# A change to a kernel

A Trainium2 kernel in raw Bass. Each change is traced through the code before it is run; then its result is given, and at the end why.

## The inputs

From the reference program:

~~~python
D_MODEL = 1024
BATCH = 1
SEQ = 256
DEPTH = 1
CHUNK = 64
HEAD_DIM = 64
N_RWKV_HEADS = 8
N_FOX_HEADS = 8
D_RWKV = N_RWKV_HEADS * HEAD_DIM
D_FOX = N_FOX_HEADS * HEAD_DIM
D_MIX = D_RWKV + D_FOX
DECAY_LORA = 64
AAA_LORA = 64
GATE_LORA = 128
R_OFF = 0
K_OFF = D_RWKV
V_OFF = 2 * D_RWKV
WD_OFF = 3 * D_RWKV
AD_OFF = WD_OFF + DECAY_LORA
GD_OFF = AD_OFF + AAA_LORA
RWKV_COLS = GD_OFF + GATE_LORA
FOX_COLS = 4 * D_FOX + N_FOX_HEADS
D_IN = RWKV_COLS + FOX_COLS
Q_BLOCK = 128
N_EXPERTS = 32
TOP_K = 4
D_EXPERT = D_MODEL
SWIGLU_ALPHA = 1.702
SWIGLU_LIMIT = 7.0
EXPERT_BLOCK = 256
NORM_EPS = 1e-6
GN_EPS = 64e-5
N_MOD = 6
kernel_name = 'hybrid_rwkv7_fox_moe_adaln_block'
_drawn_inputs = setup_inputs
def setup_inputs(seed: int = 0):
    key = jax.random.key(seed)
    ks = jax.random.split(key, 32)
    f32 = jnp.float32
    L = DEPTH
    nrm = lambda k, shape, s: jax.random.normal(k, shape, f32) * s
    gain = lambda k, shape: 1.0 + 0.05 * jax.random.normal(k, shape, f32)
    return {
        'x': nrm(ks[0], (BATCH, SEQ, D_MODEL), 1.0),
        'c': nrm(ks[1], (BATCH, D_MODEL), 1.0),
        'w_ada': nrm(ks[2], (L, D_MODEL, N_MOD * D_MODEL), D_MODEL ** -0.5),
        'b_ada': nrm(ks[3], (L, N_MOD * D_MODEL), 0.02),
        'norm1_g': gain(ks[4], (L, D_MODEL)),
        'w_in': nrm(ks[5], (L, D_MODEL, D_IN), D_MODEL ** -0.5),
        'mu_shift': jax.random.uniform(ks[6], (L, RWKV_COLS), f32),
        'w0': jax.random.uniform(ks[7], (L, D_RWKV), f32, -6.0, -1.0),
        'w2': nrm(ks[8], (L, DECAY_LORA, D_RWKV), 0.5 * DECAY_LORA ** -0.5),
        'a0': nrm(ks[9], (L, D_RWKV), 0.5),
        'a2': nrm(ks[10], (L, AAA_LORA, D_RWKV), AAA_LORA ** -0.5),
        'g2': nrm(ks[11], (L, GATE_LORA, D_RWKV), GATE_LORA ** -0.5),
        'k_k': 0.85 + nrm(ks[12], (L, D_RWKV), 0.05),
        'k_a': gain(ks[13], (L, D_RWKV)),
        'r_k': nrm(ks[14], (L, N_RWKV_HEADS, HEAD_DIM), 0.1),
        'gn_w': gain(ks[15], (L, D_RWKV)),
        'gn_b': nrm(ks[16], (L, D_RWKV), 0.02),
        'b_f': jax.random.uniform(ks[17], (L, N_FOX_HEADS), f32, 1.0, 5.0),
        'q_norm_g': gain(ks[18], (L, HEAD_DIM)),
        'k_norm_g': gain(ks[19], (L, HEAD_DIM)),
        'o_norm_g': gain(ks[20], (L, HEAD_DIM)),
        'w_out': nrm(ks[21], (L, D_MIX, D_MODEL), D_MIX ** -0.5),
        'norm2_g': gain(ks[22], (L, D_MODEL)),
        'w_router': nrm(ks[23], (L, D_MODEL, N_EXPERTS), D_MODEL ** -0.5),
        'b_router': nrm(ks[24], (L, N_EXPERTS), 0.01),
        'w_gate_up': nrm(ks[25], (L, N_EXPERTS, D_MODEL, 2 * D_EXPERT), D_MODEL ** -0.5),
        'b_gate_up': nrm(ks[26], (L, N_EXPERTS, 2 * D_EXPERT), 0.02),
        'w_down': nrm(ks[27], (L, N_EXPERTS, D_EXPERT, D_MODEL), D_EXPERT ** -0.5),
        'b_down': nrm(ks[28], (L, N_EXPERTS, D_MODEL), 0.02),
        'final_g': gain(ks[29], (D_MODEL,)),
    }
def setup_inputs(seed=0):
    import zlib
    import numpy as np
    out = dict(_drawn_inputs(seed))
    spreads = {}
    factors = {'gn_w': 2.972,
     'gn_b': 4.077,
     'q_norm_g': 4.365,
     'k_norm_g': 4.3,
     'b_router': 3.106,
     'b_gate_up': 6.822,
     'b_down': 8.0}
    for name, (base, spread) in spreads.items():
        noise = np.random.default_rng([zlib.crc32(name.encode()), seed]).standard_normal(out[name].shape)
        drawn = base * np.exp(spread * noise) if base else spread * noise
        out[name] = jnp.asarray(drawn.astype(out[name].dtype))
    for name, factor in factors.items():
        out[name] = (out[name] * factor).astype(out[name].dtype)
    return out
~~~

## The kernel

This version passes the check below. Parts that the changes do not touch are left out, as marked.

~~~python
import concourse.bass as bass
from concourse import mybir
from contextlib import ExitStack
F32 = mybir.dt.float32
F32R = mybir.dt.float32r
I32 = mybir.dt.int32
I8 = mybir.dt.int8
U32 = mybir.dt.uint32
ALU = mybir.AluOpType
ACT = mybir.ActivationFunctionType
AX = mybir.AxisListType
P = 128
D = 1024
KT = D // P
T = 256
TT = T // P
# ... lines 17 to 19 left out
NC = 512
# ... lines 21 to 23 left out
NE = 32
TOPK = 4
CT = 4
# ... lines 27 to 32 left out
NADA = 6 * D // NC
NROWS = NADA - 4
# ... lines 35 to 57 left out
def build(nc, x, c, w_ada, b_ada, norm1_g, w_in, mu_shift, w0, w2, a0, a2, g2, k_k, k_a, r_k, gn_w,
          gn_b, b_f, q_norm_g, k_norm_g, o_norm_g, w_out, norm2_g, w_router, b_router, w_gate_up,
          b_gate_up, w_down, b_down, final_g, out, dbg=None):
    ctx = ExitStack()
    with ctx:
        sems = {}
        def S(name):
            if name not in sems:
                sems[name] = ctx.enter_context(nc.semaphore(name))
            return sems[name]
# ... lines 68 to 79 left out
        both = Region((nc.sbuf_base + 63) // 64 * 64)
        raw = both("raw", [P, RING, KT, NC])
        ident = both("ident", [P, P])
# ... lines 83 to 89 left out
        shT = both("shT", [P, 2, CT])
# ... lines 91 to 93 left out
        xT = moe("xT", [P, 2, CT, CAP])
# ... lines 95 to 97 left out
        gatehot = moe("gatehot", [P, TT, CT, CAP])
# ... lines 99 to 103 left out
        evg = place("evg", [P, NC], F32, base + 16 * SLOT + SLOT // 2)[0]
# ... lines 105 to 109 left out
        dn2 = [place(f"dn2_{u}", [P, 2 * D], F32, base + n * SLOT)[0] for u, n in enumerate((19, 21, 25))]
        def at_slot(n, name, shape, dt=F32, off=0):
            return place(name, shape, dt, base + n * SLOT + off)[0]
# ... lines 113 to 116 left out
        x_sb = at_slot(4, "x_sb", [P, TT, D])
# ... lines 118 to 127 left out
        loraa = at_slot(16, "loraa", [P, 2, T], off=2048)
# ... lines 129 to 131 left out
        pr = at_slot(17, "pr", [P, 2, 3 * P])
        nBb = at_slot(17, "nBb", [P, NF, P], off=2048)
        e_b = at_slot(18, "e_b", [P, NF, T])
# ... lines 135 to 140 stand in the diff
        g_f = at_slot(19, "g_f", [P, NF, T])
        lora_w = at_slot(20, "lora_w", [P, NC])
        g2_sb = at_slot(20, "g2_sb", [P, NC], off=2048)
        bonus = at_slot(20, "bonus", [P, NF, T])
        first4 = at_slot(21, "first4", [P, NC])
        kinv = at_slot(21, "kinv", [P, T])
        R0 = at_slot(21, "R0", [P, NF, P])
        nBbt = at_slot(21, "nBbt", [P, NC], off=2048)
# ... lines 149 to 151 left out
        Kb = at_slot(24, "Kb", [P, NF, P], off=2048)
        prT = at_slot(24, "prT", [P, 2, 3 * P])
        Vt = at_slot(4, "Vt", [P, TT, NC])
        MV0 = at_slot(5, "MV0", [P, NC])
        MVA = at_slot(10, "MVA", [P, NH, 2, HD])
        Kbt = at_slot(5, "Kbt", [P, NC], off=2048)
# ... lines 158 to 164 left out
        oinv = at_slot(11, "oinv", [P, T], off=2048)
        yinv = at_slot(11, "yinv", [P, T], off=3072)
        ring_at = (nc.sbuf_base + 63) // 64 * 64
        LR = place("LR", [P, NU, 4, P], F32, ring_at + 4 * KT * NC * 4)[0]
        t_at = ring_at + SRING * KT * NC * 4
# ... lines 170 to 186 left out
        csw = tail("csw", [P, KT, CAP + NROWS - 1])
        sumsel = tail("sumsel", [P, NROWS])
        rowv = at_slot(16, "rowv", [NROW, P])
        xsq = at_slot(8, "xsq", [P, TT, D])
# ... lines 191 to 199 left out
        mid4 = tail("mid4", [P, NC])
        TMA = at_slot(0, "TMA", [P, NH, 2, HD])
        TMV0 = at_slot(2, "TMV0", [P, NC], off=2048)
# ... lines 203 to 207 left out
        x1 = at_slot(4, "x1", [P, TT, D])
        gate1 = at_slot(6, "gate1", [P, D])
        shrow = at_slot(9, "shrow", [KT, P])
        scale2 = at_slot(8, "scale2", [P, D])
# ... lines 212 to 218 stand in the diff
        brt = rt("brt", [P, NE])
        logits = rt("logits", [P, TT, NE])
# ... lines 221 to 238 left out
        biasT = at_slot(16, "biasT", [P, NE, 4, 4])
        xtmp = at_slot(23, "xtmp", [P, TT, NC])
        isum = rt("isum", [P, 1])
# ... lines 242 to 247 left out
        x1q = at_slot(16, "x1q", [P, D])
        gate2 = at_slot(8, "gate2", [P, D])
        yo = at_slot(4, "yo", [P, TT, D])
        yq = at_slot(6, "yq", [P, D])
        ss3 = at_slot(7, "ss3", [P, 4])
        rs3 = at_slot(7, "rs3", [P, 2], off=64)
        mod_d = nc.dram_tensor("mod_rows", [4 * D], F32, kind="Internal").ap()
        cum_d = nc.dram_tensor("cum_rows", [NH * T], F32, kind="Internal").ap()
        bank = [ctx.enter_context(nc.psum_tensor(f"bank{i}", [P, NC], F32)) for i in range(8)]
# ... lines 257 to 264 left out
        where = {u: n for n, u in enumerate(stream)}
# ... lines 266 to 269 left out
        place_of = {m: n for n, m in enumerate(ORDER)}
        def used(n):
# ... lines 272 to 274 left out
            return {'ada': (S("ada_used"), j + 1), 'out': (S("wo_mm"), 3 + j)}[kind]
# ... lines 276 to 281 left out
        def gu_src(e, u):
            return gu_view[bass.ds(e, 1), :, u:u + 1, :].rearrange("e p k n -> (e p) (k n)")
        def dn_src(e, u):
# ... lines 285 to 291 stand in the diff
        def dn_slab(u, p):
            return dn2[u][:, :] if p and u < 3 else ring_half(8 + u)
        def dn_in(u, p):
            return S(f"dn_loaded{u}_{p}" if u < 3 else "dn_loaded3")
        def load_gu(sp, e, u, p):
            sp.dma_start(gu_slab(u, p), gu_src(e, u)).then_inc(S(f"gu_loaded{u}_{p}"), 16)
        def load_dn(sp, e, u, p):
            sp.dma_start(dn_slab(u, p), dn_src(e, u)).then_inc(dn_in(u, p), 16)
        last = raw[:, RING_ORDER[0], :, :].rearrange("p k n -> p (k n)")
        fg = last[:, 3 * D:4 * D]
        def pairs(b, at=0):
            first = at + b // 2 * 2 * P + b % 2
            return slice(first, first + 2 * P - 1, 2)
        def halves(half):
            return slice(half * HD, half * HD + HD), slice((1 - half) * HD, (1 - half) * HD + HD)
        def tile_of(h):
            return h // 2, slice(HD * (h % 2), HD * (h % 2) + HD)
# ... lines 309 to 312 left out
        def _(sp):
            sp.dma_start(x_sb[:, :, :], x[0].rearrange("(t p) n -> p t n", p=P)).then_inc(S("x_in"), 16)
            for n, (kind, j) in enumerate(stream):
                if n >= SRING:
                    sp.wait_ge(*used(n - SRING))
                if n == 2:
                    sp.wait_ge(S("rows_in"), 16 * NROWDMA)
                src = {'ada': w_ada, 'in': w_in, 'out': w_out}[kind][0]
                w = min(NC, src.shape[1] - j * NC)
                sp.dma_start(raw[:, slot_of(n), :, 0:w], wview(src)[:, :, j * NC:j * NC + w])\
                  .then_inc(S(f"w_loaded{n % SRING}"), 16)
            ring_free = {1: used(NS - 3), 3: (S("tx_mm"), 3), 4: (S("y_mm"), 3), 5: (S("y_mm"), 3)}
            for cc in range(KT):
                sp.wait_ge(*ring_free[RING_ORDER[cc // 2]])
                load_gu(sp, 0, cc, 0)
# ... lines 328 to 343 stand in the diff
                for u in range(KT):
                    sp.wait_ge(*gu_done(before, u))
                    load_gu(sp, e + 1, u, p)
            def next_dn(e, before, p):
                for u in range(3):
                    sp.wait_ge(*dn_done(before, u))
                    load_dn(sp, e, u, p)
            before = sp.value_load(last_item[0:1, 0:1], min_val=0, max_val=NI)
            next_gu(1, before, 0)
            with sp.Fori(1, NE // 2 - 1) as q:
                for p in range(2):
                    e = 2 * q + p
                    before = sp.value_load(last_item[0:1, bass.ds(e - 2, 1)], min_val=0, max_val=NI)
                    next_dn(e, before, p)
                    before = sp.value_load(last_item[0:1, bass.ds(e - 1, 1)], min_val=0, max_val=NI)
                    next_gu(e, before, 1 - p)
            before = sp.value_load(last_item[0:1, NE - 4:NE - 3], min_val=0, max_val=NI)
            next_dn(NE - 2, before, 0)
            before = sp.value_load(last_item[0:1, NE - 3:NE - 2], min_val=0, max_val=NI)
            next_gu(NE - 2, before, 1)
            next_dn(NE - 1, before, 1)
            before = sp.value_load(last_item[0:1, NE - 2:NE - 1], min_val=0, max_val=NI)
            sp.wait_ge(*gu_done(before, 1))
            sp.dma_start(fg, final_g.partition_broadcast(P)).then_inc(S("end_in"), 16)
            for n in range(2 * TT):
                t, cols = n // 2, slice(n % 2 * NC, (n % 2 + 1) * NC)
                sp.wait_ge(S("out_ready"), n + 1)
                sp.dma_start(out[0, t * P:(t + 1) * P, cols], yo[:, t, cols]).then_inc(S("out_done"), 16)
            sp.wait_ge(S("out_done"), 16 * 2 * TT)
        @block.gpsimd
        def _(pool):
# ... lines 375 to 383 left out
            step(g.memset(ident[:, :], 0.0))
            keep(ident[:, :], [[-1, P]], 0, 1, ALU.not_equal, 1.0)
# ... lines 386 to 395 left out
            for half in range(2):
                rows = slice(half * HD, half * HD + HD)
                step(g.tensor_copy(hsum[:, half:half + 1], blk[:, half * HD:half * HD + 1]))
                step(g.tensor_copy(identd[rows, :], ident[rows, rows]))
            step(g.memset(hsum[:, 2:CAP], 0.0))
            step(g.tensor_scalar(center[:, :], blk[:, :], -1.0 / HD, None, ALU.mult))
            g.tensor_tensor(center[:, :], center[:, :], ident[:, :], ALU.add).then_inc(S("consts"), 1)
            step(g.memset(lev[:, :, :], 0))
            step(g.memset(levT[:, :, :], 0))
            for n, m in enumerate(LEVELS):
# ... lines 406 to 411 left out
            for half in range(2):
                rows = slice(half * HD, half * HD + HD)
# ... lines 414 to 425 left out
            for part in range(4):
                hs = slice(2 * part, 2 * part + 2)
                mask = causal[:, :].unsqueeze(1).to_broadcast([P, 2, P])
                step(g.tensor_tensor(cumm[:, hs, :], cumb[:, hs, 0:P], mask, ALU.add))
                g.tensor_tensor(cumb[:, hs, P:T], cumb[:, hs, P:T], mask, ALU.add).then_inc(S("tiles_ready"), 1)
                pool.wait_ge(S("tiles_ready"), part + 1)
            pool.wait_ge(S("p_mm"), INT)
            g.memset(TF[HD:P, :, 0:HD], 0.0).then_inc(S("tiles_ready"), 1)
            pool.wait_ge(S("tiles_ready"), 5)
# ... lines 435 to 438 left out
            pool.dma_start(wr[:, :, :], wview(w_router[0])).then_inc(S("late2_in"), 16)
            pool.wait_ge(S("mod_out"), 16)
            for n, t in enumerate((gate1, scale2)):
                row = (0, 2)[n]
                pool.dma_start(t[:, :], mod_d[row * D:(row + 1) * D].partition_broadcast(P))\
                    .then_inc(S("late_in"), 16)
            for q in range(CT):
                pool.dma_start(bdn[q * NE:(q + 1) * NE, :], b_down[0]).then_inc(S("late2_in"), 16)
            pool.dma_start(brt[:, :], b_router[0].partition_broadcast(P)).then_inc(S("late2_in"), 16)
            pool.dma_start(shrow[:, :], mod_d[D:2 * D].rearrange("(r p) -> r p", p=P)).then_inc(S("late_in"), 16)
            pool.dma_start(shcol[:, :], mod_d[D:2 * D].rearrange("(p k) -> p k", p=P)).then_inc(S("late_in"), 16)
# ... lines 450 to 456 stand in the diff
                   allow_small_or_imprecise_dtypes=True).then_inc(S("consts"), 1)
            step(g.iota(least[:, :], pattern=[[CAP, MAXB]], base=0, channel_multiplier=0,
# ... lines 459 to 462 left out
            def weigh(i):
# ... lines 464 to 467 left out
                for t in range(TT):
                    ins = g.tensor_tensor(gatehot[:, t, :, :], onehot[:, t, :].unsqueeze(1).to_broadcast([P, CT, CAP]),
                                          gates[:, t, bass.ds(e_i, 1)].unsqueeze(2).to_broadcast([P, CT, CAP]),
# ... lines 471 to 474 left out
            pool.wait_ge(S("moe_free"), 1)
# ... lines 476 to 479 left out
        def _(act_e):
            a = nc.scalar
            nrows = 0
            for name, src in (('c', c[0]), ('norm1_g', norm1_g[0]), ('mu_shift', mu_shift[0]), ('w0', w0[0]),
                              ('a0', a0[0]), ('k_k', k_k[0]), ('k_a', k_a[0]), ('gn_w', gn_w[0]),
                              ('gn_b', gn_b[0]), ('b_ada', b_ada[0, 0:2 * D])):
# ... lines 486 to 510 left out
            act_e.wait_ge(S("ada_used"), 4)
            a.activation(first4[:, :], bank[4][:, :], ACT.Copy).then_inc(S("quarters_ready"), 1)
# ... lines 513 to 570 left out
            act_e.wait_ge(S("ada_used"), 8)
            a.activation(mid4[:, :], bank[4][:, :], ACT.Copy).then_inc(S("quarters_ready"), 1)
            act_e.wait_ge(S("tm_src"), 3)
            act_e.dma_start(brows[:, :], b_ada[0, 2 * D:].rearrange("(r n) -> r n", n=NC)).then_inc(S("brows_in"), 16)
            def take_tm(n):
# ... lines 576 to 579 left out
                a.activation(dst, src, ACT.Copy).then_inc(S("tm_ev"), 1)
# ... lines 581 to 589 left out
            for cc in range(TT):
                act_e.wait_ge(S("mv_mm"), cc + 1)
                dst = MVA[:, :, 0, :] if cc else MV0[:, :].rearrange("p (h v) -> p h v", h=NH)
                a.activation(dst, bank[2 + cc][:, :].rearrange("p (h v) -> p h v", h=NH), ACT.Copy).then_inc(S("mv_ev"), 1)
            take_tile(23)
            root(qkinv, 2 * T, 2)
            def take_x(s):
# ... lines 597 to 599 left out
                rows = slice(0, P) if s < STEPS - 2 else slice(0, HD)
                a.activation(XT_[rows, s % 2, :], bank[4][rows, :], ACT.Copy).then_inc(S("x_ev"), 1)
# ... lines 602 to 613 left out
            def soften(h):
                act_e.wait_ge(S("smax"), h + 1)
                for t in range(TT):
                    cols = slice(0, P) if t == 0 else slice(P, 3 * P)
# ... lines 618 to 620 left out
            def take_prT(h):
# ... lines 622 to 624 left out
                a.activation(prT[:, h % 2, :], bank[5][:, 0:3 * P], ACT.Copy).then_inc(S("prT_ready"), 1)
            for h in range(4):
                soften(h)
                take_x(8 + h)
# ... lines 629 to 635 stand in the diff
                                          (TMA[:, 4:8, :, :].rearrange("p h a v -> p (h a v)"), 7))):
                act_e.wait_ge(S("tx_mm"), n + 1)
                a.activation(dst, bank[b][:, :], ACT.Copy).then_inc(S("tx_ev"), 1)
# ... lines 639 to 641 left out
            a.activation(Z1[:, :, :], bank[4][:, 0:T].rearrange("p (m v) -> p m v", m=NF), ACT.Copy)\
             .then_inc(S("z_ev"), 1)
            for t in range(2):
                act_e.wait_ge(S("y_mm"), 2 + t)
                a.activation(yT[:, 2 * t:2 * t + 2, :], bank[(7, 4)[t]][:, :].rearrange("p (m t) -> p m t", m=2),
                             ACT.Copy).then_inc(S("yT_ready"), 1)
            take_prT(5)
            soften(6)
            for t in range(2):
# ... lines 651 to 656 stand in the diff
            act_e.wait_ge(S("mrows_ready"), 1)
            act_e.dma_start(mod_d.rearrange("(r n) -> r n", n=NC), mrows[:, :]).then_inc(S("mod_out"), 16)
# ... lines 659 to 666 left out
            def take_h2(t, n):
                act_e.wait_ge(S("h2_T"), 2 * t + n + 1)
                a.activation(h2T[:, 4 * n:4 * n + 4, t * P:(t + 1) * P],
                             bank[(0, 1, 0, 1)[2 * t + n]][:, :].rearrange("p (k t) -> p k t", k=4), ACT.Copy)\
# ... lines 671 to 674 left out
            act_e.wait_ge(S("x1_ready"), 2)
# ... lines 676 to 680 left out
            def scale_rows(t):
# ... lines 682 to 684 left out
                a.activation(h2[:, t, :], h2[:, t, :], ACT.Copy, scale=rs2[:, t:t + 1]).then_inc(S("h2_ready"), 1)
            act_e.wait_ge(S("x1_ready"), 3)
            a.activation(x1q[:, 0:NC], x1[:, 1, 0:NC], ACT.Square, accum_out=ss2[:, 1:2]).then_inc(S("ss_ready"), 1)
# ... lines 688 to 690 left out
            act_e.wait_ge(S("x1_ready"), 4)
            a.activation(x1q[:, NC:D], x1[:, 1, NC:D], ACT.Square, accum_out=ss2[:, 2:3]).then_inc(S("ss_ready"), 1)
            act_e.wait_ge(S("ms_ready"), 3)
            a.activation(rs2[:, 1:2], ss2[:, 1:2], ACT.Sqrt).then_inc(S("rms_ready"), 1)
# ... lines 695 to 701 stand in the diff
            i.then_inc(S("tiles_ready"), 1)
            act_e.wait_ge(S("gT_mm"), 1)
            a.activation(gT[:, :], bank[3][:, 0:T], ACT.Copy).then_inc(S("gT_ready"), 1)
            def take_gu(i):
                act_e.wait_ge(S("gu_mm"), 8 * i + 8)
                act_e.wait_ge(S("turned"), i + 1)
                a.activation(evg[:, :], bank[0][:, :], ACT.Copy).then_inc(S("gu_ev"), 1)
            def take_xg(i):
                act_e.wait_ge(S("xg_mm"), i + 1)
                a.activation(xg[:, :], bank[3][:, 0:NQ], ACT.Copy).then_inc(S("xg_ready"), 1)
            def take_scat(i):
# ... lines 713 to 715 left out
                a.activation(scat[:, :], bank[3][:, T:2 * T], ACT.Copy).then_inc(S("scat_ready"), 1)
# ... lines 717 to 724 left out
            def last_slab(e, after):
                act_e.wait_ge(S("dn_mm"), 4 * after)
                load_dn(act_e, e + 1, 3, 0)
            act_e.wait_ge(S("moe_free"), 1)
# ... lines 729 to 731 left out
            a.activation(sig[:, 0, 0, 0:1], ident[:, 0:1], ACT.Silu)
# ... lines 733 to 748 left out
            a.activation(spare[:, :], ident[:, 0:1], ACT.Sqrt)
            act_e.wait_ge(S("scattered"), after + 1)
            def square(n):
                t, cols = n // 2, slice(n % 2 * NC, (n % 2 + 1) * NC)
# ... lines 753 to 764 left out
        def _(dve):
# ... lines 766 to 771 left out
            def ts(out_, in_, s1, s2, op0, op1=None):
                return v.tensor_scalar(out_, in_, s1, s2, op0, op1) if op1 is not None \
                    else v.tensor_scalar(out_, in_, s1, None, op0)
# ... lines 775 to 783 left out
            ts(ss[:, :], ss[:, :], 1.0 / D, NORM_EPS, ALU.mult, ALU.add).then_inc(S("ms_ready"), 1)
            dve.wait_ge(S("rms_ready"), 1)
            step(v.reciprocal(rs[:, :], rs[:, :]))
            for t in range(TT):
                ts(x_sb[:, t, :], x_sb[:, t, :], rs[:, t:t + 1], None, ALU.mult).then_inc(S("xn_ready"), 1)
            dve.wait_ge(S("csig"), 1)
            dve.wait_ge(S("consts"), 2)
            tt(csw[:, :, NROWS - 1], csil[:, :], colof('c', 0, 8), ALU.mult).then_inc(S("csw_ready"), 1)
# ... lines 792 to 794 left out
            v.tensor_copy(hback[:, :].rearrange("p (h c) -> p h c", h=2),
                          sumsel[:, 0:2].unsqueeze(2).to_broadcast([P, 2, HD])).then_inc(S("hback_ready"), 1)
# ... lines 797 to 856 left out
            ts(kinv[:, :], bank[2][:, 0:T], 1e-24, None, ALU.max).then_inc(S("hms"), 1)
# ... lines 858 to 913 left out
            ts(qkinv[:, :], bank[5][:, :], 1.0 / HD, NORM_EPS, ALU.mult, ALU.add).then_inc(S("hms"), 1)
# ... lines 915 to 951 left out
            def weigh(h):
# ... lines 953 to 957 left out
                dve.wait_ge(S("tiles_ready"), h // 2 + 1)
# ... lines 959 to 963 left out
                ts(rmax[:, h % 2, :], rmax[:, h % 2, :], -1.0, None, ALU.mult).then_inc(S("smax"), 1)
# ... lines 965 to 1002 left out
            ts(yinv[:, :], bank[6][:, 0:T], 1.0 / HD, GN_EPS, ALU.mult, ALU.add).then_inc(S("hms"), 1)
# ... lines 1004 to 1012 left out
            for t in range(2):
                dve.wait_ge(S("osq"), t + 1)
                tt(mix_f[:, 2 * t:2 * t + 2, :], pairs_of(2 + t), pf[:, 12 + 2 * t:14 + 2 * t, :], ALU.mult)\
                    .then_inc(S("mixf_ready"), 1)
            dve.wait_ge(S("sums_mm"), 17)
            ts(oinv[:, :], bank[5][:, 0:T], 1.0 / HD, NORM_EPS, ALU.mult, ALU.add).then_inc(S("hms"), 1)
            inverse(oinv, T, 4)
            dve.wait_ge(S("mixf_ready"), 2)
# ... lines 1021 to 1023 left out
            i.then_inc(S("mixf_ready"), 1)
# ... lines 1025 to 1031 left out
            def add_router_rows(n):
                t, j = n // 2, n % 2
                cols = slice(j * NC, (j + 1) * NC)
                dve.wait_ge(S("wo_mm"), n + 1)
# ... lines 1036 to 1038 left out
            def add_mix(n):
                t, j = n // 2, n % 2
                cols = slice(j * NC, (j + 1) * NC)
                step(tt(xtmp[:, 1, :], bank[WO_BANK[n]][:, :], gate1[:, cols], ALU.mult))
                tt(x1[:, t, cols], x1[:, t, cols], xtmp[:, 1, :], ALU.add).then_inc(S("x1_ready"), 1)
# ... lines 1044 to 1046 left out
            add_router_rows(2)
            dve.wait_ge(S("ss_ready"), TT + 1)
            ts(ss2[:, 0:1], ss2[:, 0:1], 1.0 / D, NORM_EPS, ALU.mult, ALU.add).then_inc(S("ms_ready"), 1)
# ... lines 1050 to 1056 stand in the diff
            dve.wait_ge(S("x1_ready"), 4)
            v.memset(evy[:, :], 0.0).then_inc(S("turned"), 1)
            v.memset(scat[:, :], 0.0).then_inc(S("scat_ready"), 1)
            dve.wait_ge(S("ss_ready"), TT + 2)
            step(ts(ss2[:, 1:2], ss2[:, 1:2], 1.0 / D, NORM_EPS, ALU.mult, ALU.add))
# ... lines 1062 to 1066 left out
            stt(ss2[:, 1:2], ss2[:, 2:3], 1.0 / D, ss2[:, 1:2], ALU.mult, ALU.add).then_inc(S("ms_ready"), 1)
# ... lines 1068 to 1087 left out
            v.tensor_reduce(sel[:, :, :], gk[:, :, :, :].rearrange("p t k e -> p t e k"), AX.X, ALU.add)\
                .then_inc(S("sel_ready"), 1)
# ... lines 1090 to 1097 left out
            v.tensor_reduce(gates[:, :, :], gk[:, :, :, :].rearrange("p t k e -> p t e k"), AX.X, ALU.add)\
                .then_inc(S("sel_ready"), 1)
            v.memset(bias_i[:, :, :], 0.0).then_inc(S("moe_free"), 1)
            dve.wait_ge(S("rank_mm"), 1)
# ... lines 1102 to 1106 left out
            step(stt(pos[:, :, :], bexc[:, :].unsqueeze(1).to_broadcast([P, TT, NE]), float(CAP),
                     bank[2][:, 0:TT * NE].rearrange("p (t e) -> p t e", t=TT), ALU.mult, ALU.add))
            step(stt(pos[:, :, :], pos[:, :, :], 1.0, sel[:, :, :], ALU.add, ALU.mult))
            for t in range(TT):
                i = ts(onehot[:, t, :], slots[:, :], pos[:, t, 0:1], None, ALU.is_equal)
            i.then_inc(S("onehot_ready"), 1)
            def take_xT(i):
                dve.wait_ge(S("xT_mm"), i + 1)
                tt(xT[:, :, :, :].rearrange("p b q c -> p (b q) c"),
                   bank[3][:, 0:T].rearrange("p (b q c) -> p (b q) c", b=2, q=CT),
                   shT[:, :, :].rearrange("p b q -> p (b q)").unsqueeze(2).to_broadcast([P, 2 * CT, CAP]), ALU.add)\
                    .then_inc(S("xT_ready"), 1)
            step(ts(icmp[:, :], binc[:, :], iota_p[:, 0:1], None, ALU.is_le))
            step(v.tensor_reduce(isum[:, :], icmp[:, :], AX.X, ALU.add))
            ts(isum[:, :], isum[:, :], float(NE - 1), None, ALU.min).then_inc(S("sel_ready"), 1)
            ts(last_item[:, :], binc[0:1, :], -1.0, None, ALU.add).then_inc(S("items_ready"), 1)
            ts(n_items[:, :], binc[0:1, NE - 1:NE].to_broadcast([1, 2]), float(-NE), None, ALU.add).then_inc(S("items_ready"), 1)
            v.memset(first_item[:, 0:1], 0).then_inc(S("items_ready"), 1)
            v.tensor_copy(first_item[:, 1:NE + 1], binc[0:1, :]).then_inc(S("items_ready"), 1)
# ... lines 1126 to 1132 stand in the diff
            dve.wait_ge(S("rank_mm"), 2)
            v.tensor_copy(items[:, :], bank[2][0:1, 3 * P:3 * P + NI + 3]).then_inc(S("items_ready"), 1)
            dve.wait_ge(S("items_ready"), 5)
            dve.wait_ge(S("biasT_ready"), 1)
            dve.wait_ge(S("tiles_ready"), 7)
# ... lines 1138 to 1146 left out
            def select(i):
                e_i = dve.value_load(items[0:1, bass.ds(i + 1, 1)], min_val=0, max_val=NE - 1)
                for t in range(TT):
                    ins = ts(onehot[:, t, :], slots[:, :], pos[:, t, bass.ds(e_i, 1)], None, ALU.is_equal)
                ins.then_inc(S("onehot_ready"), 1)
            def pick_tokens(i, body):
                body.step("slots", ts(slots[:, :], slots[:, :], float(CAP), None, ALU.add))
# ... lines 1154 to 1157 left out
            def pick_bias(i, body):
                e = dve.value_load(items[0:1, bass.ds(i + 1, 1)], min_val=0, max_val=NE - 1)
                body.step("bias", v.tensor_copy(bias_i[:, :, :].rearrange("p b j -> p (b j)"),
                                                biasT[:, bass.ds(e, 1), :, :].rearrange("p e b j -> p (e b j)")))
            turned = bank[2][:, :].rearrange("p (b j c) -> p b j c", b=4, j=4)
            def join(i, body):
# ... lines 1164 to 1168 left out
                ts(gated[:, :, :, :], gated[:, :, :, :], LIMIT, None, ALU.min).then_inc(S("gate_ready"), 1)
                tt(ups[:, :, :, :], turned[:, :, 2:4, :],
                   bias_i[:, :, 2:4].unsqueeze(3).to_broadcast([P, 4, 2, CAP]), ALU.add).then_inc(S("tr_ev"), 1)
            def act(i, body):
                dve.wait_ge(S("tr_ev"), i + 2)
                body.step("clip", ts(ups[:, :, :, :], ups[:, :, :, :], 1.0 - LIMIT, 1.0 + LIMIT, ALU.max, ALU.min))
# ... lines 1175 to 1222 left out
        def _(pe):
            mm, tr = nc.tensor.matmul, nc.tensor.transpose
            pe.wait_ge(S("consts"), 1)
            pe.wait_ge(S("rows_in"), 16 * NROWDMA)
            tr(bank[5][:, 0:NROW], rowv[:, :], ident[0:NROW, 0:NROW]).then_inc(S("rowsT"), 1)
            def ada_rows(j, row, first, last_, b=4):
                n = where[('ada', j)]
                pe.wait_ge(*loaded(n))
                for half in range(2):
                    for q in range(CT):
                        k = CT * half + q
                        i = mm(bank[b][q * CAP:(q + 1) * CAP, :], csw[:, k, NROWS - 1 - row:NROWS - 1 - row + CAP],
                               raw[:, slot_of(n), k, :], start=first and half == 0, stop=last_ and half == 1)
                i.then_inc(S("ada_used"), 1)
# ... lines 1237 to 1247 left out
            pe.wait_ge(S("quarters_ready"), 1)
# ... lines 1249 to 1326 left out
            def build_lr(us):
                pe.wait_ge(S("A_ready"), 1)
                for u in us:
                    cc, (m, rows) = u // NH, tile_of(u % NH)
                    b = bank[4 + u % 4]
                    if u == 0:
                        pe.wait_ge(S("quarters_ready"), 2)
# ... lines 1334 to 1397 left out
            def level_t(s):
# ... lines 1399 to 1401 left out
                for n in range(GU8):
                    u = GU8 * g + n
                    at = slice(n * BLK, (n + 1) * BLK)
# ... lines 1405 to 1436 left out
            turn_tm(6)
            def late_rows(js):
# ... lines 1439 to 1445 stand in the diff
                    n = (t + 1) * P
                    for h in (2 * pair, 2 * pair + 1):
# ... lines 1448 to 1452 left out
            def turn_probs(h):
# ... lines 1454 to 1456 left out
                for b in range(3):
                    i = tr(bank[5][:, b * P:(b + 1) * P], pr[:, h % 2, b * P:(b + 1) * P], ident[:, :])
                i.then_inc(S("pr_T"), 1)
            def attend(h):
                m, rows = tile_of(h)
                pe.wait_ge(S("prT_ready"), h + 1)
                vcols = slice(h * HD, (h + 1) * HD)
# ... lines 1464 to 1477 left out
            def outputs(u, last_):
                cc, h = u // NH, u % NH
                m, rows = tile_of(h)
                vcols = slice(h * HD, (h + 1) * HD)
                o = bank[(7, 4)[m // 2]][rows, (m % 2) * T + cc * P:(m % 2) * T + (cc + 1) * P]
                mm(o, Vt[:, cc, vcols], LR[:, u, 3, :], start=last_ or m % 2 == 0, stop=False)
                return mm(o, (TMA[:, h, 0, :] if cc else TMV0[:, vcols]), LR[:, u, 1, :], start=False, stop=last_)
            scores(0)
# ... lines 1486 to 1492 stand in the diff
                if h >= 2:
                    attend(h - 2)
            level_t(11)
            pe.wait_ge(S("T_up"), 2 + STEPS)
            pe.wait_ge(S("tiles_ready"), 5)
# ... lines 1498 to 1502 left out
            for h in range(NH):
                m, rows = tile_of(h)
                vcols = slice(h * HD, (h + 1) * HD)
# ... lines 1506 to 1528 left out
            pe.wait_ge(S("quarters_ready"), 3)
# ... lines 1530 to 1534 left out
                mm(bank[(7, 4)[t]][:, :], center[:, :], yT[:, 2 * t:2 * t + 2, :].rearrange("p m t -> p (m t)"),
                   start=True, stop=True).then_inc(S("sums_mm"), 1)
            pe.wait_ge(S("ysq_ready"), 2)
# ... lines 1538 to 1544 stand in the diff
            turn_probs(6)
            pe.wait_ge(S("inv_ready"), 3)
            pe.wait_ge(S("mrows_ready"), 1)
# ... lines 1548 to 1564 left out
            pe.wait_ge(S("mixf_ready"), 2)
            mix_out(2, 0).then_inc(S("half_used"), 1)
            pe.wait_ge(S("inv_ready"), 4)
            back_heads(oinv, 0, (1, 5), 17)
            mix_out(3, 0).then_inc(S("half_used"), 1)
            pe.wait_ge(S("mixf_ready"), 3)
            def turn_h2(t, n):
# ... lines 1572 to 1574 left out
                for k in range(4):
                    i = tr(bank[(0, 1, 0, 1)[2 * t + n]][:, k * P:(k + 1) * P],
                           h2[:, t, (4 * n + k) * P:(4 * n + k + 1) * P], ident[:, :])
# ... lines 1578 to 1585 left out
            def open_out(n):
                pe.wait_ge(S("x1_ready"), n + 1)
                i = mm(bank[4 + n][:, :], ident[:, :], x1[:, n // 2, n % 2 * NC:(n % 2 + 1) * NC], start=True, stop=False)
                return i
            for n in range(3):
                mix_out(n, 1).then_inc(S("wo_mm"), 1)
            turn_h2(0, 0)
            turn_h2(0, 1)
            mix_out(3, 1).then_inc(S("wo_mm"), 1)
# ... lines 1595 to 1597 left out
            tr(bank[5][:, NE:NE + KT], shrow[:, :], ident[0:KT, 0:KT])
            mm(bank[5][:, 0:NE], ones[:, :], shw[:, :], start=True, stop=True).then_inc(S("shw_mm"), 1)
            route(0)
# ... lines 1601 to 1610 stand in the diff
            open_out(2)
            pe.wait_ge(S("sel_ready"), 1)
# ... lines 1613 to 1617 left out
            mm(bank[2][:, NE:2 * NE], stri[:, :], sel[:, 1, :], start=False, stop=True)\
                .then_inc(S("rank_mm"), 1)
            open_out(3).then_inc(S("x1_taken"), 1)
            pe.wait_ge(S("sel_ready"), 2)
            for t in range(TT):
                for q in range(CT):
                    i = mm(bank[3][q * NE:(q + 1) * NE, t * P:(t + 1) * P], gates[:, t, :], ident[:, :],
                           start=True, stop=True)
            i.then_inc(S("gT_mm"), 1)
            def gather(i):
                pe.wait_ge(S("onehot_ready"), i + 1)
                if not isinstance(i, int):
                    pe.wait_ge(S("xT_ready"), i)
                    pe.wait_ge(S("scat_ready"), i)
                for t in range(TT):
                    for j in range(CT):
                        g = mm(bank[3][j * CAP:(j + 1) * CAP, 0:NQ], onehot[:, t, :],
                               h2[:, t, j * NQ:(j + 1) * NQ], start=t == 0, stop=t == TT - 1)
                g.then_inc(S("xg_mm"), 1)
            def turn_tokens(i):
                pe.wait_ge(S("xg_ready"), i + 1)
                for b in range(NQ // P):
                    g = tr(bank[3][:, b * P:(b + 1) * P], xg[:, b * P:(b + 1) * P], ident[:, :])
                g.then_inc(S("xT_mm"), 1)
            def turn_gates(i):
                pe.wait_ge(S("gatehot_ready"), i + 1)
                pe.wait_ge(S("xg_ready"), i + 2)
                for t in range(TT):
                    g = tr(bank[3][:, T + t * P:T + (t + 1) * P],
                           gatehot[:, t, :, :].rearrange("p j c -> p (j c)"), ident[:, :])
                g.then_inc(S("st_mm"), 1)
            def gate_up(i, u, p, q):
# ... lines 1650 to 1653 left out
                for j in range(CT):
                    g = mm(bank[0][j * CAP:(j + 1) * CAP, :], xT[:, u % 2, u // 2, :],
                           gu_slab(u, p)[:, j * NC:(j + 1) * NC], start=u == 0, stop=u == KT - 1)
                g.then_inc(S("gu_mm"), 1)
            def down(i, p, q):
                pe.wait_ge(S("aT_ready"), i + 1)
                pe.wait_ge(S("y_ev"), i + 1)
                for u in range(4):
                    pe.wait_ge(dn_in(u, p), 16 * (q + 1) if u < 3 else 16 * (2 * q + p + 1))
                    for k in (2 * u, 2 * u + 1):
                        for j in range(CT):
                            at = (k % 2) * D + j * NQ
# ... lines 1666 to 1668 left out
            def turn(i):
                pe.wait_ge(S("gu_ev"), i + 2)
                pe.wait_ge(S("tr_ev"), i + 1)
                for b in range(4):
                    g = tr(bank[2][:, b * P:(b + 1) * P], evg[:, pairs(b)], ident[:, :])
# ... lines 1674 to 1681 left out
            def scatter_part(part, last_):
                for j in range(CT):
                    t = (j + part) % TT
                    rows = slice(j * CAP, (j + 1) * CAP)
# ... lines 1686 to 1698 stand in the diff
                for half in range(NOUT):
                    q = 2 * t + half
# ... lines 1701 to 1706 stand in the diff
                after = pe.value_load(first_item[0:1, bass.ds(2 * q, 1)], min_val=0, max_val=NI)
                for p in range(2):
                    e, first = 2 * q + p, after
                    after = pe.value_load(first_item[0:1, bass.ds(e + 1, 1)], min_val=0, max_val=NI)
                    with pe.Fori(first, after) as i:
                        for u in range(KT):
                            gate_up(i, u, p, q)
                        gather(i + 1)
# ... lines 1715 to 1717 left out
                        turn_tokens(i + 1)
# ... lines 1719 to 1724 left out
def kernel(**inputs):
# ... lines 1726 to 1734 left out
    args.append(nc.dram_tensor("out", (1, T, D), F32, kind="ExternalOutput").ap())
# ... lines 1736 to 1738 left out
_INS = ['x', 'c', 'w_ada', 'b_ada', 'norm1_g', 'w_in', 'mu_shift', 'w0', 'w2', 'a0', 'a2', 'g2', 'k_k', 'k_a',
        'r_k', 'gn_w', 'gn_b', 'b_f', 'q_norm_g', 'k_norm_g', 'o_norm_g', 'w_out', 'norm2_g', 'w_router',
        'b_router', 'w_gate_up', 'b_gate_up', 'w_down', 'b_down', 'final_g']
~~~

## The check

Each version is built for the chip and then run in the instruction-level simulator with its race detector on. The run must end, and the outputs must be finite and agree with the reference within bounds. A version can fail by a data race, a semaphore race, a deadlock, NaN or inf, wrong values, a read of memory that it has not written, or a refusal by the build. The simulator fills memory that was never written with NaN and refuses most reads of bytes that still belong to an earlier tile.

## Change 1, to the kernel above

~~~diff
--- before.py
+++ after.py
@@ -135,6 +135,7 @@
         mix_f = at_slot(18, "mix_f", [P, NF, T])
         last8 = at_slot(18, "last8", [P, NC])
         mrows = at_slot(18, "mrows", [NROWS, NC])
+        last7 = at_slot(23, "last7", [P, NC])
         brows = at_slot(18, "brows", [NROWS, NC], off=2048)
         lev = at_slot(19, "lev", [P, len(LEVELS), P], I8)
         levT = at_slot(19, "levT", [P, len(LEVELS), P], I8, off=1024)
@@ -212,7 +213,7 @@
         n2g = at_slot(7, "n2g", [P, D])
         h2 = at_slot(10, "h2", [P, TT, D])
         h2T = at_slot(12, "h2T", [P, KT, T])
-        bgu = at_slot(14, "bgu", [NE, 2 * D])
+        bgu = at_slot(9, "bgu", [P, NC], off=2048)
         wr = at_slot(0, "wr", [P, KT, NE])
         bdn = at_slot(1, "bdn", [P, D])
         rt = Region(base + 2 * SLOT)
@@ -285,7 +286,7 @@
             return dn_view[bass.ds(e, 1), :, u:u + 1, :].rearrange("e p u n -> (e p) (u n)")
         def ring_half(cc):
             return raw[:, RING_ORDER[cc // 2], 4 * (cc % 2):4 * (cc % 2) + 4, :].rearrange("p k n -> p (k n)")
-        ODD = (17, 6, 12, 14, 8, 4, 0, 2)
+        ODD = (14, 17, 6, 12, 8, 4, 0, 2)
         odd = [at_slot(n, f"odd{u}", [P, 2 * D]) for u, n in enumerate(ODD)]
         def gu_slab(u, p):
             return odd[u][:, :] if p else ring_half(u)
@@ -328,16 +329,23 @@
             sp.wait_ge(S("mixr_ready"), 1)
             for u in range(2):
                 load_dn(sp, 1, u, 1)
-            for n, u in enumerate((0, 2)):
-                sp.wait_ge(S("half_used"), n + 1)
-                load_dn(sp, 0, u, 0)
+            sp.wait_ge(S("half_used"), 1)
+            load_dn(sp, 0, 0, 0)
+            sp.wait_ge(S("mixf_ready"), 3)
+            load_gu(sp, 1, 0, 1)
+            sp.wait_ge(S("half_used"), 2)
+            load_dn(sp, 0, 2, 0)
             for j, u in enumerate((1, 3)):
                 sp.wait_ge(*used(NS - 2 + j))
                 load_dn(sp, 0, u, 0)
-            free = {17: (S("wo_mm"), 4), 6: (S("x1_ready"), 4), 8: (S("tiles_ready"), 7), 14: (S("bias_T"), 1),
+            free = {17: (S("wo_mm"), 4), 6: (S("x1_ready"), 4), 8: (S("tiles_ready"), 7),
                     12: (S("router_mm"), 1), 4: (S("x1_taken"), 1), 0: (S("init_mm"), 1), 2: (S("items_ready"), 5)}
             for u, n in enumerate(ODD):
+                if u == 0:
+                    continue
                 sp.wait_ge(*free[n])
+                if n == 8:
+                    sp.wait_ge(S("bias_T"), 1)
                 load_gu(sp, 1, u, 1)
             load_dn(sp, 1, 2, 1)
             def next_gu(e, before, p):
@@ -450,7 +458,8 @@
             pool.dma_start(shprod[:, :, :], w_router[0].rearrange("(p k) e -> p k e", p=P)).then_inc(S("late_in"), 16)
             pool.wait_ge(S("shw_ready"), 1)
             pool.dma_start(gate2[:, :], mod_d[3 * D:4 * D].partition_broadcast(P)).then_inc(S("late2_in"), 16)
-            pool.dma_start(bgu[:, :], b_gate_up[0]).then_inc(S("late2_in"), 16)
+            for q in range(CT):
+                pool.dma_start(bgu[q * NE:(q + 1) * NE, :], b_gate_up[0, :, q * NC:(q + 1) * NC]).then_inc(S("late2_in"), 16)
             step(g.memset(stri[:, :], 1.0))
             keep(stri[:, :], [[1, P]], -1, -1)
             g.iota(iota_e[:, :], pattern=[[1, NE]], base=0, channel_multiplier=0,
@@ -629,7 +638,7 @@
                 if h:
                     take_prT(h - 1)
             soften(4)
-            act_e.wait_ge(S("ada_used"), NADA)
+            act_e.wait_ge(S("ada_used"), NADA - 1)
             a.activation(last8[:, :], bank[3][:, :], ACT.Copy).then_inc(S("quarters_ready"), 1)
             take_prT(3)
             for n, (dst, b) in enumerate(((TMV0[:, :], 4), (TMA[:, 0:4, :, :].rearrange("p h a v -> p (h a v)"), 6),
@@ -651,6 +660,8 @@
                 act_e.wait_ge(S("sums_mm"), 12 + t)
                 src = bank[(7, 4)[t]][:, :].rearrange("p (m t) -> p m t", m=2)
                 a.activation(ysq[:, 2 * t:2 * t + 2, :], src, ACT.Square).then_inc(S("ysq_ready"), 1)
+            act_e.wait_ge(S("ada_used"), NADA)
+            a.activation(last7[:, :], bank[0][:, :], ACT.Copy).then_inc(S("quarters_ready"), 1)
             root(yinv, T, 3)
             act_e.wait_ge(S("mod_mm"), 1)
             a.activation(mrows[:, :], bank[0][0:NROWS, :], ACT.Copy).then_inc(S("mrows_ready"), 1)
@@ -695,7 +706,7 @@
             scale_rows(1)
             act_e.wait_ge(S("tdiff"), 1)
             a.activation(texp[:, :, :], texp[:, :, :], ACT.Exp).then_inc(S("texp_ready"), 1)
-            act_e.wait_ge(S("late2_in"), 16 * 8)
+            act_e.wait_ge(S("late2_in"), 16 * 11)
             for j in range(CT):
                 rows = slice(j * CAP, (j + 1) * CAP)
                 i = a.activation(gate2q[rows, :], gate2[rows, j * NQ:(j + 1) * NQ], ACT.Copy, scale=1.0 / ALPHA)
@@ -1050,7 +1061,7 @@
             add_mix(2)
             dve.wait_ge(S("rms_ready"), 2)
             v.reciprocal(rs2[:, 0:1], rs2[:, 0:1]).then_inc(S("rms_ready"), 1)
-            dve.wait_ge(S("late2_in"), 16 * 8)
+            dve.wait_ge(S("late2_in"), 16 * 11)
             tt(bdn[:, :], bdn[:, :], gate2[:, :], ALU.mult).then_inc(S("tiles_ready"), 1)
             add_router_rows(3)
             add_mix(3)
@@ -1126,7 +1137,7 @@
             dve.wait_ge(S("bias_T"), 1)
             bT = bank[1][:, :].rearrange("p (s e) -> p s e", e=NE)
             for j in range(4):
-                i = ts(biasT[:, :, :, j].rearrange("p e b -> p b e"), bT[:, 4 * j:4 * j + 4, :], float(j // 2),
+                i = ts(biasT[:, :, :, j].rearrange("p e b -> p b e"), bT[:, j:16:4, :], float(j // 2),
                        None, ALU.add)
             i.then_inc(S("biasT_ready"), 1)
             take_xT(0)
@@ -1439,7 +1450,7 @@
                 for j in js:
                     if j == 4:
                         pe.wait_ge(S("tm_ev"), 7)
-                    ada_rows(4 + j, j, j == 4, j == NROWS - 1, 3)
+                    ada_rows(4 + j, j, j == 4, j == NROWS - 2, 3)
             def scores(pair):
                 pe.wait_ge(S("s_ev"), 2 * pair)
                 for t in range(TT):
@@ -1486,7 +1497,8 @@
             for h in range(1, 5):
                 level_t(6 + h)
                 level_x(7 + h)
-                late_rows((3 + h,))
+                if h < 4:
+                    late_rows((3 + h,))
                 if h % 2 == 0:
                     scores(h // 2)
                 turn_probs(h - 1)
@@ -1538,7 +1550,10 @@
             head_sums(ysq, 6)
             pe.wait_ge(S("brows_in"), 16)
             pe.wait_ge(S("s_ev"), 7)
+            ada_rows(NADA - 1, NROWS - 1, True, True, 0)
+            pe.wait_ge(S("quarters_ready"), 4)
             mm(bank[0][0:NROWS, :], sumsel[:, :], mid4[:, :], start=True, stop=False)
+            mm(bank[0][0:NROWS, :], sumsel[:, :], last7[:, :], start=False, stop=False)
             mm(bank[0][0:NROWS, :], sumsel[:, :], last8[:, :], start=False, stop=False)
             mm(bank[0][0:NROWS, :], ident[0:NROWS, 0:NROWS], brows[:, :], start=False, stop=True).then_inc(S("mod_mm"), 1)
             attend(5)
@@ -1601,10 +1616,10 @@
             turn_h2(1, 1)
             open_out(0)
             route(1).then_inc(S("router_mm"), 1)
-            pe.wait_ge(S("late2_in"), 16 * 8)
+            pe.wait_ge(S("late2_in"), 16 * 11)
             pe.wait_ge(S("h2T_ready"), 4)
-            for r in range(16):
-                i = tr(bank[1][:, r * NE:(r + 1) * NE], bgu[:, pairs(r % 4, r // 4 * NC)], ident[0:NE, 0:NE])
+            for r in range(4):
+                i = tr(bank[1][:, r * P:(r + 1) * P], bgu[:, pairs(r)], ident[:, :])
             i.then_inc(S("bias_T"), 1)
             pe.wait_ge(S("tdiff"), 1)
             open_out(1)
@@ -1686,13 +1701,6 @@
                     o = bank[4 + 2 * t + j // 2][:, (j % 2) * NQ:(j % 2 + 1) * NQ]
                     g = mm(o, scat[rows, t * P:(t + 1) * P], evy[rows, :], start=False, stop=last_)
                 return g
-            pe.wait_ge(S("moe_free"), 1)
-            pe.wait_ge(S("h2_ready"), TT)
-            pe.wait_ge(S("gT_ready"), 1)
-            gather(0)
-            pe.wait_ge(S("sel_ready"), 3)
-            mm(bank[2][0:1, 3 * P:4 * P], isum[:, 0:1], ident[:, :], start=True, stop=True).then_inc(S("rank_mm"), 1)
-            turn_tokens(0)
             pe.wait_ge(S("gT_ready"), 1)
             pe.wait_ge(S("tiles_ready"), 7)
             for t in range(TT):
@@ -1701,6 +1709,13 @@
                     rows = slice(q * NE, (q + 1) * NE)
                     mm(bank[4 + q][:, :], gT[rows, t * P:(t + 1) * P], bdn[rows, half * NC:(half + 1) * NC],
                        start=False, stop=False).then_inc(S(("gu_ev", "y_ev", "tr_ev", "init_mm")[q]), 1)
+            pe.wait_ge(S("moe_free"), 1)
+            pe.wait_ge(S("h2_ready"), TT)
+            pe.wait_ge(S("gT_ready"), 1)
+            gather(0)
+            pe.wait_ge(S("sel_ready"), 3)
+            mm(bank[2][0:1, 3 * P:4 * P], isum[:, 0:1], ident[:, :], start=True, stop=True).then_inc(S("rank_mm"), 1)
+            turn_tokens(0)
             pe.wait_ge(S("items_ready"), 4)
             pe.wait_ge(S("biasT_ready"), 1)
             with pe.Fori(0, NE // 2) as q:
~~~

### Trace

1. The hunks, in order.
   - `last7` is added at slot 23 (2 KiB).
   - `bgu` goes from `[NE, 2*D]` at slot 14 to `[P, NC]` at slot 9, offset 2048.
   - `ODD` becomes (14, 17, 6, 12, 8, 4, 0, 2).
   - SP loads `odd0` after `mixf_ready` 3, and slot 8 gains a `bias_T` wait.
   - `bgu` loads as four DMAs, and the `late2_in` totals go from 8 to 11 (three waits).
   - `last8` waits for `NADA - 1`, and ACT gains the `last7` copy.
   - The `biasT` source slice becomes `j:16:4`.
   - The late-row stop moves to `NROWS - 2`, and h = 4 issues no late row.
   - PE gains `ada_rows(11, 7)` into bank 0 and one more sum matmul.
   - Sixteen bias transposes become four.
   - The initial bank 4 to 7 matmuls move ahead of `gather(0)`.

2. Slot size: `x_sb` (8 KiB) at 4, `gate1` (4 KiB) at 6 and `h2` (8 KiB) at 10, next to `h2T` at 12, fit SLOT = 4096. The new `bgu` takes 2 KiB in the upper half of slot 9. `shrow` takes the first 512 bytes there, and `gate2` and `scale2` end with slot 8. No printed neighbour overlaps.

3. Does an earlier reader of slot 9 still run when `bgu` lands? Pool issues the DMAs after `pool.wait_ge(S("shw_ready"), 1)`, a late point. `xsq`, which spans slots 8 and 9, belongs to the first norm. Any hidden tenant of the upper half is not printed.

4. `late2_in`: `wr` 1, four `bdn`, `brt` 1, `gate2` 1 and four `bgu` make 11, so 176. ACT, DVE and PE all wait for `16 * 11`, the full total. The Trainium skill's DMA page says only the full 16 per transfer proves landing; with all eleven summed, no partial count can satisfy these waits.

5. Bias layout. Partition q*32+e of `bgu` holds `b_gate_up[e, q*512:(q+1)*512]`. Transpose r puts column `pairs(r)` in bank 1 at r*128 + q*32 + e. In 32-column groups that is s = 4r+q. DVE takes s = j, j+4, j+8, j+12, so q = j and b = r. The old code had s = 4q+r and took `4*j:4*j+4`: the same q = j, b = r. For r = 3 the slice is 257 to 512 step 2, 128 elements. The four outputs fill 512 fp32, one bank. The layout agrees.

6. `odd4` at slots 8 and 9 now overwrites `bgu`. SP waits `tiles_ready` 7 (`gate2` consumed) and `bias_T` 1 (`bgu` consumed). `shrow` is transposed on PE before `route(0)`, hence before `bias_T`; PE matmuls complete in program order. Closed.

7. Late rows. NADA = 12 and NROWS = 8. h = 1, 2, 3 issue rows 4, 5, 6 in bank 3, start at 4 and stop at 6. `ada_used` then reads 11, the value ACT now waits for. Does `last8` now overwrite slot 18 too early? ACT runs `soften(4)` first, which waits `smax` 5; that needs `scores(2)`, issued at h = 4 after `level_x(11)`. So PE has passed the old late-row point.

8. Row 7: `ada_rows(NADA - 1, NROWS - 1, True, True, 0)`. Its window is `csw[:, k, 0:32]`, with column 7 the silu column, so row 7 of every 32-row group is filled. For half 0 each q has start true; the Trainium skill's PSUM page gives the cleared zone as bank × written quadrant, so the four q groups do not clear each other. Half 1 accumulates. All 128 × 512 elements of bank 0 are written, so the `last7` copy reads nothing stale.

9. Bank 0 order: the matmuls stand behind the same `s_ev` 7 wait that freed bank 0 for the mod rows. ACT reads bank 0 after `ada_used` 12 and increments `quarters_ready`. Its count is first4 1, mid4 2, last8 3, last7 4. PE waits for 4 before `start=True` into bank 0. The three sums (`mid4` rows 0 to 3, `last8` 4 to 6, `last7` 7) give each row once, provided the other `csw` columns are zero, as the earlier rows need too.

10. Could that wait be a cycle? Before `last7`, ACT needs `take_prT(5)`, `soften(6)` and `sums_mm` 12 and 13. PE has itself waited `ysq_ready` 2, which ACT raises after those. ACT's next need is `ada_used` 12, raised ahead of PE's wait. `root(yinv)` comes later and needs only `head_sums`, already issued. No cycle.

11. Does late use of ring and `csw` collide with SP? There are 22 stream tiles (12 + 8 + 2). `ring_free[1]` is `used(NS - 3)`, slot 19 % 3 = 1, and by its form follows that tile's consumption; a later `ada_used` 12 only delays loads. `csw` shares the `tail` region with `sumsel` and `mid4`, which are read right after the new matmuls, so a reuse of the region that spares those probably spares `csw`; the region's base is not printed.

12. `odd0` at slots 14 and 15 is loaded at `mixf_ready` 3, much earlier than the old `bias_T`. Is a tenant still read? `mix_out(3, 0)` on PE is not covered by `mixf_ready` 3, so the rwkv mix must not live there. Its line is left out. The old free rule for slot 17, `wo_mm` 4, suits `mix_f` at 18. `h2T` ends at 14 and `biasT` and `x1q` begin at 16. SP's waits `half_used` 1, `mixf_ready` 3, `half_used` 2 match PE's production without a cycle, since `mixf_ready` 3 needs only `back_heads`.

13. `last7` at slot 23: `xtmp` there is written by DVE after `wo_mm`, which on PE follows the sum reading `last7`. Former tenants of slot 23 are left out.

14. The moved initial matmuls need `gT_ready` and `tiles_ready` 7, from Pool, ACT and DVE work that precedes any `gather(0)` result. `open_out(0)` to `open_out(3)` have already opened banks 4 to 7. The `gu_ev`, `y_ev` and `tr_ev` increments now come even earlier than the ones ACT and DVE add. `gather(0)` keeps its three waits, and `rank_mm` 2 still follows 1.

15. No printed line yields a failure. The riskiest access is the `odd0` DMA into slots 14 and 15, closed as far as visible by `sp.wait_ge(S("mixf_ready"), 3)`; next is the `last7` write in slot 23. If either hidden tenant is alive, a data race would be met first. The forecast is a pass, with that reserve.

Verdict before the run: it passes the check (chance of passing: 70 in 100).

### Result

The version passed the check.

## Why change 1 passed

A near version failed with a data race:

~~~text
PsumBankConflict: PSUM bank conflict (core 0): PE WRITE(bank1) and the earlier PE WRITE(bank1) both use PSUM bank 1, partitions 0-31, and nothing orders them: the earlier instruction is PE instruction #1260 and engine PE is only synchronized with PE instructions through #1247. PSUM collision: two Tensor Engine matmuls from different row tiles (stationary operands at SBUF partitions 0 and 32, tiling mode 32x128) write the same PSUM bank quadrant (partitions 0-127 and 0-127) without ordering. The PE array runs different row tiles of one tiling mode concurrently; on trn2 this is NRT error 1004 (PSUM_COLLISION) at 4 or more fp32 columns per matmul and silently wrong sums at 1-2 columns.
[cut]
~~~

From that version to this one:

~~~diff
--- before.py
+++ after.py
@@ -1138,5 +1138,5 @@
             bT = bank[1][:, :].rearrange("p (s e) -> p s e", e=NE)
             for j in range(4):
-                i = ts(biasT[:, :, :, j].rearrange("p e b -> p b e"), bT[:, 4 * j:4 * j + 4, :], float(j // 2),
+                i = ts(biasT[:, :, :, j].rearrange("p e b -> p b e"), bT[:, j:16:4, :], float(j // 2),
                        None, ALU.add)
             i.then_inc(S("biasT_ready"), 1)
@@ -1619,7 +1619,6 @@
             pe.wait_ge(S("late2_in"), 16 * 11)
             pe.wait_ge(S("h2T_ready"), 4)
-            for r in range(16):
-                rows = slice(r // 4 * NE, (r // 4 + 1) * NE)
-                i = tr(bank[1][:, r * NE:(r + 1) * NE], bgu[rows, pairs(r % 4)], ident[rows, rows])
+            for r in range(4):
+                i = tr(bank[1][:, r * P:(r + 1) * P], bgu[:, pairs(r)], ident[:, :])
             i.then_inc(S("bias_T"), 1)
             pe.wait_ge(S("tdiff"), 1)
~~~

The likeliest place to break was the turn of the new `bgu`, now packed as `[P, NC]` with four column blocks on partitions 0, 32, 64 and 96. The passing code reads all 128 partitions at once: `tr(bank[1][:, r * P:(r + 1) * P], bgu[:, pairs(r)], ident[:, :])`. Its four transposes into bank 1 therefore use the whole array, with no separate row tiles.

The near version sliced `bgu[rows, pairs(r % 4)]` with `rows = slice(r // 4 * NE, ...)`. Its sixteen transposes start at partitions 0, 32, 64 and 96 and all write bank 1. The message names two PE writes of bank 1, stationary operands at partitions 0 and 32, tiling mode 32x128. The pair is likely the first transpose with `r // 4 == 1` and one with `r // 4 == 0`.

The rule stands in the message and on the Trainium skill's PSUM page: different row tiles of one tiling mode must not write one bank quadrant at the same time, and software must order them. The kernel before the change kept `bgu` on partitions 0-31, a single row tile.

The wider transposes put block s = 4r+q where 4q+r stood. `bT[:, j:16:4, :]` takes s = j, j+4, j+8, j+12, so each `biasT` column keeps its values.

The trace in hindsight. The forecast was right. Step 5 decided the values: its s = 4r+q and the 128 elements from 257 recount correctly. It never asked which row tiles write bank 1, the fault of the near version, so that risk was passed by rather than closed.

Step 12 is false in "`mixf_ready` 3 needs only back_heads": DVE also has `dve.wait_ge(S("mixf_ready"), 2)` before that increment, behind `osq` 2 and `sums_mm` 17. No printed line makes these waits need a load that SP issues after its own `mixf_ready` 3 wait, and the run ended, so there is no cycle. Step 10 slips in the same way: `root(yinv)` needs more than `head_sums`, since DVE's `ts(yinv[:, :], bank[6][:, 0:T], ...)` must first write `yinv` and raise `hms`.

Steps 3, 11, 12 and 13 rested on left-out lines or a guess about earlier tenants of slots 9, 14, 15 and 23 and of the tail region. The pass settles those in the simulator; no run on a chip is shown.

To carry over. When a change packs an operand over several 32-partition groups, check whether the matmuls or transposes that read it slice those groups separately into one PSUM bank, and whether the reader's block order was changed with the writer's.
